# A change to a kernel

A Trainium2 kernel in Tile for eight cores. Each change is traced through the code before it is run; then its result is given, and at the end why.

## The inputs

From the reference program:

~~~python
D_MODEL = 1024
BATCH = 1
SEQ = 1024
DEPTH = 1
HEAD_DIM = 64
N_HEADS_A = 8
N_HEADS_B = 8
N_KV_B = 2
GQA_GROUP = N_HEADS_B // N_KV_B
D_A = N_HEADS_A * HEAD_DIM
D_B = N_HEADS_B * HEAD_DIM
D_KV_B = N_KV_B * HEAD_DIM
D_MIX = D_A + D_B
SPLITS = (D_A, 2 * D_A, 3 * D_A, 4 * D_A, 4 * D_A + D_B, 4 * D_A + D_B + D_KV_B, 4 * D_A + D_B + 2 * D_KV_B)
D_IN = 4 * D_A + 2 * D_B + 2 * D_KV_B
DIL_PATTERNS = ((128, 1), (512, 4), (2048, 16))
BLOCK = 128
GRID_W = 64
ROPE_THETA = 10000.0
N_BUCKETS = 32
MAX_DISTANCE = 1024
PLE_DIM = 256
EPS = 1e-6
NEG_INF = -1e30
kernel_name = "hybrid_dilated_gqa2drope_encoder_layer"
_drawn_inputs = setup_float32
def setup_float32(seed: int = 0) -> dict:
    key = jax.random.key(0)
    ks = jax.random.split(key, 13)
    f32 = jnp.float32
    x = jax.random.normal(ks[0], (BATCH, SEQ, D_MODEL), f32)
    p = jax.random.normal(ks[1], (DEPTH, BATCH, SEQ, PLE_DIM), f32)
    ln_g = 1.0 + 0.02 * jax.random.normal(ks[2], (DEPTH, D_MODEL), f32)
    w_in = jax.random.normal(ks[3], (DEPTH, D_MODEL, D_IN), f32) * D_MODEL ** -0.5
    qn_a = 1.0 + 0.02 * jax.random.normal(ks[4], (DEPTH, HEAD_DIM), f32)
    kn_a = 1.0 + 0.02 * jax.random.normal(ks[5], (DEPTH, HEAD_DIM), f32)
    qn_b = 1.0 + 0.02 * jax.random.normal(ks[6], (DEPTH, HEAD_DIM), f32)
    kn_b = 1.0 + 0.02 * jax.random.normal(ks[7], (DEPTH, HEAD_DIM), f32)
    w_out = jax.random.normal(ks[8], (DEPTH, D_MIX, D_MODEL), f32) * D_MIX ** -0.5
    w_ple = jax.random.normal(ks[9], (DEPTH, PLE_DIM, D_MODEL), f32) * PLE_DIM ** -0.5
    w_pgate = jax.random.normal(ks[10], (DEPTH, D_MODEL, D_MODEL), f32) * D_MODEL ** -0.5
    rel_bias = 0.5 * jax.random.normal(ks[11], (N_BUCKETS, N_HEADS_A), f32)
    return {"x": x, "p": p, "ln_g": ln_g, "w_in": w_in, "qn_a": qn_a, "kn_a": kn_a,
            "qn_b": qn_b, "kn_b": kn_b, "w_out": w_out, "w_ple": w_ple,
            "w_pgate": w_pgate, "rel_bias": rel_bias}
def setup_float32(seed=0):
    import zlib
    import numpy as np
    out = dict(_drawn_inputs(seed))
    spreads = {}
    factors = {'ln_g': 8.0,
     'qn_a': 8.0,
     'kn_a': 8.0,
     'qn_b': 8.0,
     'kn_b': 8.0,
     'rel_bias': 2.916,
     'p': 3.567,
     'w_ple': 3.582,
     'w_pgate': 5.101}
    for name, (base, spread) in spreads.items():
        noise = np.random.default_rng([zlib.crc32(name.encode()), seed]).standard_normal(out[name].shape)
        drawn = base * np.exp(spread * noise) if base else spread * noise
        out[name] = __import__('jax').numpy.asarray(drawn.astype(out[name].dtype))
    for name, factor in factors.items():
        out[name] = (out[name] * factor).astype(out[name].dtype)
    return out
def setup_inputs():
    return {k: jnp.asarray(v).astype(jnp.bfloat16) for k, v in setup_float32(0).items()}
~~~

## The kernel

This version passes the check below.

~~~python
import math
import numpy as np
from concourse import mybir, bass
from concourse.kernels.custom_comms.mesh import tile_mesh_alltoall_device, tile_mesh_allgather_device
F = mybir.ActivationFunctionType
A = mybir.AluOpType
X = mybir.AxisListType
ET = mybir.EngineType
BF = mybir.dt.bfloat16
FH = mybir.dt.float16
F32 = mybir.dt.float32
CORES = ("core_a", "core_b", "hbm")
EPS = 1e-6
MASK = -60000.0
GROUPS = [list(range(8))]
def input_shard_spec():
    return {"rel_bias": (None, CORES)}
def _bucket(rel):
    n = np.abs(rel)
    nf = np.maximum(n, 8).astype(np.float32)
    large = 8 + (np.log(nf / np.float32(8)) / np.float32(math.log(1024 / 8)) * np.float32(8)).astype(np.int32)
    large = np.minimum(large, 15)
    return np.where(rel > 0, 16, 0) + np.where(n < 8, n, large)
def _bias_const():
    o = np.zeros((33, 4, 512), np.float32)
    i = np.arange(512) - 255
    for s in range(4):
        d = i if s < 2 else -i
        if s % 2 == 0:
            c = (np.abs(d) <= 64).astype(int)
        else:
            c = (np.abs(d) <= 64).astype(int) + (d % 4 == 0)
            d = 4 * d
        o[_bucket(d), s, np.arange(512)] = 1.0
        o[32, s] = np.where(c > 0, np.log(np.maximum(c, 1)), MASK)
    return o.reshape(33, 2048).astype(np.float16)
def _rope_const():
    n = 16
    inv = (10000.0 ** (-np.arange(n, dtype=np.float32) / n)).astype(np.float32)
    t = np.arange(1024)
    ang = np.concatenate([(t // 64)[:, None] * inv, (t % 64)[:, None] * inv], -1).astype(np.float32)
    out = np.stack([np.cos(ang), np.sin(ang)], 1)
    return out.reshape(8, 128, 2, 32).transpose(1, 2, 0, 3).reshape(128, 512).astype(np.float16)
def kernel(tc, ins, outs):
    nc = tc.nc
    pid = nc.sync.partition_id()
    pidv = nc.vector.partition_id()
    x = ins["x"][0]
    w = ins["w_in"][0]
    V, S, G, T = nc.vector, nc.scalar, nc.gpsimd, nc.tensor
    eye = np.eye(128, dtype=np.float32)
    ident_c = nc.inline_tensor(np.concatenate([eye, eye[::-1]], 1).astype(np.float16), name="ident_c")
    rope_c = nc.inline_tensor(_rope_const(), name="rope_c")
    bias_c = nc.inline_tensor(_bias_const(), name="bias_c")
    bvec_d = nc.dram_tensor("bvec_d", [4, 512], FH)
    v_d = nc.dram_tensor("v_d", [1024, 65], FH)
    with tc.sbuf_pool(name="cst", bufs=1) as cst, tc.sbuf_pool(name="wk", bufs=2) as wk, \
            tc.psum_pool(name="pA", bufs=3) as pA, tc.psum_pool(name="pS", bufs=2) as pS, \
            tc.manual_schedule(engines={ET.PE, ET.Activation, ET.DVE, ET.SP}):
        def big():
            return pA.tile([128, 1024], F32, name="a")
        idj = cst.tile([128, 256], FH, name="idj")
        ident, anti = idj[:, 0:128], idj[:, 128:256]
        gl = cst.tile([8, 128], BF, name="gl")
        xT = cst.tile([128, 8, 1024], BF, name="xT")
        wraw = cst.tile([128, 8, 8, 64], BF, name="wraw")
        wv = w.rearrange("(k p) n -> p k n", p=128)
        def load_w(eng, c, js, me):
            mq = me // 4
            offs = [me * 64, me * 64 + 2048, me * 64 + 512, mq * 64 + 2560,
                    me * 64 + 1024, me * 64 + 1536, mq * 64 + 2688, me * 64 + 2816]
            ks = slice(4 * c, 4 * c + 4)
            for j in js:
                eng.dma_start(out=wraw[:, ks, j, :], in_=wv[:, ks, bass.ds(offs[j], 64)])
        G.dma_start(out=gl[:], in_=ins["ln_g"][0].rearrange("(k p) -> k p", p=128))
        rbb = cst.tile([32, 1], BF, name="rbb")
        G.dma_start(out=rbb[:], in_=ins["rel_bias"][:, :])
        ms_, mg_ = nc.scalar.partition_id(), nc.gpsimd.partition_id()
        S.dma_start(out=idj[:], in_=ident_c[:])
        bias_s = cst.tile([33, 2048], FH, name="bias_s")
        S.dma_start(out=bias_s[:], in_=bias_c[:])
        rope = cst.tile([128, 2, 8, 32], FH, name="rope")
        gbc = cst.tile([128, 2, 64], BF, name="gbc")
        ga2 = cst.tile([64, 2], BF, name="ga2")
        load_w(nc.sync, 0, range(3), pid)
        load_w(S, 0, range(3, 6), ms_)
        load_w(G, 0, range(6, 8), mg_)
        for k in range(8):
            nc.sync.dma_start_transpose(out=xT[:, k, :], in_=x[:, k * 128:(k + 1) * 128])
        for c in range(2):
            if c == 1:
                load_w(S, c, range(4), ms_)
                load_w(G, c, range(4, 8), mg_)
            else:
                G.dma_start(out=gbc[:, 0, :], in_=ins["qn_b"][0:1, :].broadcast_to([128, 64]))
                G.dma_start(out=gbc[:, 1, :], in_=ins["kn_b"][0:1, :].broadcast_to([128, 64]))
                G.dma_start(out=rope[:].rearrange("p a b c -> p (a b c)"), in_=rope_c[:])
        G.dma_start(out=ga2[:, 0:1], in_=ins["qn_a"][0:1, :].rearrange("a d -> d a"))
        G.dma_start(out=ga2[:, 1:2], in_=ins["kn_a"][0:1, :].rearrange("a d -> d a"))
        dum = cst.tile([1, 2], F32, name="dum")
        wz = cst.tile([128, 512], BF, name="wz")
        V.memset(wz[:], 0.0)
        V.memset(dum[:], 1.0)
        S.activation(dum[:, 0:1], dum[:, 0:1], F.Sqrt)
        ones = cst.tile([128, 1], BF, name="ones")
        V.memset(ones[:], 1.0)
        rb = cst.tile([33, 1], FH, name="rb")
        V.memset(rb[:], 1.0)
        warm0 = big()
        def heat(n, warm=None):
            warm = warm if warm is not None else warm0
            for _ in range(n):
                T.matmul(warm[:, 0:512], wz[:, 0:128], wz[:], start=True, stop=True)
        heat(7)
        V.tensor_copy(rb[0:32, :], rbb[:])
        identb = cst.tile([128, 128], BF, name="identb")
        V.tensor_copy(identb[:], ident)
        lg = cst.tile([128, 8], F32, name="lg")
        lgp = pS.tile([128, 8], BF, name="s")
        T.transpose(lgp[:], gl[:], identb[0:8, 0:8])
        V.tensor_copy(lg[:], lgp[:])
        brow = cst.tile([1, 2048], FH, name="brow")
        heat(3)
        for j in range(2):
            bp = big()
            for h in range(2):
                T.matmul(bp[0:1, h * 512:(h + 1) * 512], rb[:], bias_s[:, j * 1024 + h * 512:j * 1024 + (h + 1) * 512], start=True, stop=True)
            V.tensor_copy(brow[:, j * 1024:(j + 1) * 1024], bp[0:1, :])
        heat(16)
        nc.sync.dma_start(out=bvec_d[:].rearrange("a b -> (a b)").unsqueeze(0), in_=brow[:])
        strips = cst.tile([128, 4, 384], FH, name="strips")
        bsrc = bvec_d[0:1, 0:384]
        nc.sync.dma_start(out=strips[:], in_=bass.AP(bsrc.tensor, bsrc.offset, [[1, 128], [512, 4], [1, 384]]))
        gsc = cst.tile([128, 2, 64], F32, name="gsc")
        G.tensor_scalar(gsc[:, 0, :], gbc[:, 0, :], 0.125, None, A.mult)
        G.tensor_copy(gsc[:, 1, :], gbc[:, 1, :])
        gsw = cst.tile([128, 2, 64], F32, name="gsw")
        gv = gsc[:].rearrange("p a (b c) -> p (a b) c", c=2)
        gw = gsw[:].rearrange("p a (b c) -> p (a b) c", c=2)
        G.tensor_scalar(gw[:, :, 0:1], gv[:, :, 1:2], -1.0, None, A.mult)
        G.tensor_copy(gw[:, :, 1:2], gv[:, :, 0:1])
        RC = cst.tile([128, 8, 2, 64], FH, name="RC")
        RS = cst.tile([128, 8, 2, 64], FH, name="RS")
        for j in range(2):
            for c in range(2):
                for dst, tb, gg in ((RC, 0, gsc), (RS, 1, gsw)):
                    d = dst[:, :, j, :].rearrange("p t (d c) -> p t d c", c=2)[:, :, :, c]
                    g1 = gg[:, j:j + 1, :].rearrange("p o (d c) -> p o d c", c=2)[:, :, :, c]
                    G.tensor_tensor(d, rope[:, tb], g1.broadcast_to([128, 8, 32]), A.mult)
        qA = cst.tile([128, 1024], FH, name="qA")
        kA = cst.tile([128, 1024], FH, name="kA")
        qB = cst.tile([128, 1024], FH, name="qB")
        kB = cst.tile([128, 1024], FH, name="kB")
        vg = cst.tile([128, 8, 2, 130], FH, name="vg")
        wt = cst.tile([128, 8, 512], FH, name="wt")
        epx = cst.tile([128, 4, 2], F32, name="epx")
        rx = cst.tile([128, 8], F32, name="rx")
        rt = cst.tile([128, 4, 8], F32, name="rt")
        ssq = cst.tile([128, 8, 4], F32, name="ssq")
        qk = cst.tile([128, 8, 4, 64], FH, name="qk")
        gA = cst.tile([64, 1], F32, name="gA")
        pj = [None] * 8
        bigs = []
        for t in range(3):
            b = big()
            bigs.append(b[:])
            pj[2 * t], pj[2 * t + 1] = b[:, 0:512], b[:, 512:1024]
        def proj(i, k):
            T.matmul(pj[i], xT[:, k, i * 128:(i + 1) * 128], wt[:, k, :], start=(k == 0), stop=(k == 7))
        mp = pS.tile([128, 8], F32, name="s")
        p6 = pS.tile([128, 512], F32, name="s")
        pj[6] = p6[:]
        for k in range(8):
            V.tensor_scalar(wt[:, k, :], wraw[:, k].rearrange("p a b -> p (a b)"), lg[:, k:k + 1], None, A.mult)
            sqx = wk.tile([128, 1024], BF, name="sqx")
            S.activation(sqx[:], xT[:, k, :], F.Square)
            for i in range(4):
                proj(i, k)
            for i in range(8):
                T.matmul(mp[:, i:i + 1], sqx[:, i * 128:(i + 1) * 128], ones[:], start=(k == 0 and i == 0), stop=(k == 7), skip_group_check=True)
        for t in (qA, kA):
            V.memset(t[64:128, :], 0.0)
        for t in (qB, kB):
            V.memset(t[0:64, :], 0.0)
        V.memset(kA[64:65, :], 1.0)
        V.memset(kB[0:1, :], 1.0)
        V.memset(vg[:, :, :, 64:65], 2.0)
        V.scalar_tensor_tensor(gA[:], ga2[:, 0:1], 0.125, ga2[:, 1:2], A.mult, A.mult)
        V.tensor_scalar(rx[:], mp[:], 1.0 / 1024, EPS, A.mult, A.add)
        V.tensor_scalar(epx[:].rearrange("p t u -> p (t u)"), rx[:], EPS, None, A.mult)
        def s1(t):
            sq = wk.tile([128, 2, 256], F32, name="sq")
            if t < 3:
                S.activation(sq[:], bigs[t].rearrange("p (u c) -> p u c", u=2)[:, :, 0:256], F.Square)
            else:
                for u in range(2):
                    S.activation(sq[:, u, :], pj[6 + u][:, 0:256], F.Square)
            return sq
        def s2(t, sq):
            V.tensor_reduce(ssq[:, 2 * t:2 * t + 2, :], sq[:].rearrange("p u (h d) -> p u h d", d=64), X.X, A.add)
        def eps_sqrt(a, b):
            V.scalar_tensor_tensor(rt[:, a:b, :].rearrange("p t (u h) -> p (t u) h", u=2), ssq[:, 2 * a:2 * b, :], 1.0 / 64,
                                   epx[:, a:b, :].rearrange("p t u -> p (t u)").unsqueeze(2).broadcast_to([128, 2 * (b - a), 4]), A.mult, A.add)
            S.activation(rt[:, a:b, :], rt[:, a:b, :], F.Sqrt)
            V.reciprocal(rt[:, a:b, :], rt[:, a:b, :])
        def s3(t):
            sl = slice(2 * t, 2 * t + 2)
            fac = rt[:, t, :].rearrange("p (u h) -> p u h", u=2).unsqueeze(3).broadcast_to([128, 2, 4, 64])
            if t < 3:
                V.tensor_tensor(qk[:, sl], bigs[t].rearrange("p (u c) -> p u c", u=2)[:, :, 0:256].rearrange("p u (h d) -> p u h d", d=64), fac, A.mult)
            else:
                for u in range(2):
                    V.tensor_tensor(qk[:, 6 + u], pj[6 + u][:, 0:256].rearrange("p (h d) -> p h d", d=64), fac[:, u], A.mult)
            qb = qk[:, sl].rearrange("p u (j b) d -> p (u j) b d", b=2)[:, :, 1, :]
            qbc = qb.rearrange("p a (d c) -> p a d c", c=2)
            t1 = wk.tile([128, 4, 64], FH, name="t1")
            t2 = wk.tile([128, 4, 64], FH, name="t2")
            rc = RC[:, sl].rearrange("p u j d -> p (u j) d")
            rs = RS[:, sl].rearrange("p u j (d c) -> p (u j) d c", c=2)
            G.tensor_tensor(t1[:], qb, rc, A.mult)
            for c in range(2):
                G.tensor_tensor(t2[:].rearrange("p a (d c) -> p a d c", c=2)[:, :, :, c], qbc[:, :, :, 1 - c], rs[:, :, :, c], A.mult)
            G.tensor_tensor(qb, t1[:], t2[:], A.add)
        def vcopy(t):
            for i in (2 * t, 2 * t + 1):
                S.activation(vg[:, i].rearrange("p b (j d) -> p (b j) d", d=65)[:, :, 0:64],
                             pj[i][:, 256:512].rearrange("p (b d) -> p b d", d=64), F.Copy, scale=rx[:, i:i + 1])
        def s4a(pool, t0, n, keng):
            tp = pool.tile([64, 2, 256 * n], FH, name="a" if pool is pA else "s")
            for j in range(2):
                for u in range(2 * n):
                    T.transpose(tp[:, j, u * 128:(u + 1) * 128], qk[:, 2 * t0 + u, 2 * j, :], ident)
            cs = slice(t0 * 256, (t0 + n) * 256)
            V.tensor_scalar(qA[0:64, cs], tp[:, 0, :], gA[:], None, A.mult)
            if keng is S:
                S.copy(kA[0:64, cs], tp[:, 1, :])
            else:
                V.tensor_copy(kA[0:64, cs], tp[:, 1, :])
        def s4b(t):
            tp = pS.tile([128, 2, 256], FH, name="s")
            for j in range(2):
                for u in range(2):
                    T.transpose(tp[:, j, u * 128:(u + 1) * 128], qk[:, 2 * t + u, 2 * j:2 * j + 2].rearrange("p b d -> p (b d)"), ident)
            cs = slice(t * 256, (t + 1) * 256)
            S.copy(qB[64:128, cs], tp[64:128, 0, :])
            S.copy(kB[64:128, cs], tp[64:128, 1, :])
        def tail(i):
            for k in range(8):
                proj(i, k)
        S.activation(rx[:], rx[:], F.Sqrt)
        sq0 = s1(0)
        sq1 = s1(1)
        tail(4)
        tail(5)
        s2(0, sq0)
        V.reciprocal(rx[:], rx[:])
        s2(1, sq1)
        eps_sqrt(0, 2)
        vcopy(0)
        s3(0)
        s3(1)
        vcopy(1)
        tail(6)
        s4a(pA, 0, 2, S)
        p7 = pS.tile([128, 512], F32, name="s")
        pj[7] = p7[:]
        tail(7)
        sq2 = s1(2)
        s2(2, sq2)
        eps_sqrt(2, 3)
        s3(2)
        s4a(pA, 2, 1, V)
        sq3 = s1(3)
        vcopy(2)
        s2(3, sq3)
        eps_sqrt(3, 4)
        s3(3)
        vcopy(3)
        S.activation(dum[:, 1:2], dum[:, 1:2], F.Exp)
        heat(10, big())
        s4a(pA, 3, 1, V)
        wo = cst.tile([128, 8, 1024], BF, name="wo")
        nc.sync.dma_start(out=wo[0:64], in_=ins["w_out"][0, 0:512].rearrange("(k p) n -> p k n", p=64))
        nc.sync.dma_start(out=wo[64:128], in_=ins["w_out"][0, 512:1024].rearrange("(k p) n -> p k n", p=64))
        nc.sync.dma_start(out=v_d[:].rearrange("(i p) c -> p i c", p=128), in_=vg[:, :, 0, 0:65])
        vcl = cst.tile([128, 2, 4, 65], FH, name="vcl")
        nc.sync.dma_start(out=vcl[:].rearrange("p g r c -> p g (r c)"), in_=v_d[:].rearrange("(g p r) c -> p g (r c)", g=2, r=4))
        wp = cst.tile([128, 2, 1024], BF, name="wp")
        nc.sync.dma_start(out=wp[:], in_=ins["w_ple"][0].rearrange("(k p) n -> p k n", p=128))
        pr = cst.tile([128, 256], BF, name="pr")
        for h in range(2):
            nc.sync.dma_start(out=pr[h * 64:(h + 1) * 64, :], in_=ins["p"][0, 0, bass.ds(pid * 64 + h * 512, 64), :])
        wg = cst.tile([128, 8, 1024], BF, name="wg")
        nc.sync.dma_start(out=wg[:], in_=ins["w_pgate"][0].rearrange("(k p) n -> p k n", p=128))
        sg = cst.tile([128, 8, 2, 64], FH, name="sg")
        mA = cst.tile([128, 2, 8], FH, name="mA")
        mB = cst.tile([128, 8], FH, name="mB")
        m1n = cst.tile([1, 1024], F32, name="m1n")
        y = cst.tile([128, 8, 2, 64], BF, name="y")
        yT = cst.tile([128, 8, 128], BF, name="yT")
        rden = cst.tile([128, 2, 8], F32, name="rden")
        PA = cst.tile([128, 2, 8, 256], FH, name="PA")
        accs = cst.tile([65, 1024], BF, name="accs")
        def window(i):
            return min(max(128 * i - 64, 0), 768)
        def units(pat, g):
            out = []
            for n in range(4):
                i = 4 * g + n
                if pat == 0:
                    s = window(i)
                    out.append((slice(128 * i, 128 * i + 128), slice(s, s + 256), s - 128 * i + 128))
                else:
                    r, h = i // 2, i % 2
                    out.append((slice(r + 512 * h, r + 512 * h + 509, 4), slice(r, r + 1021, 4), 128 - 128 * h))
            return out
        def band(pat, g, rev, lhs, rhs, kk):
            sp = big()
            us = units(pat, g)
            for b in range(2):
                x0, x1 = us[2 * b][2], us[2 * b + 1][2]
                st = strips[:, 2 * rev + pat, x0:x0 + 256]
                st = bass.AP(st.tensor, st.offset, [list(st.ap[0]), [x1 - x0, 2], [1, 256]])
                T.matmul(sp[:, b * 512:(b + 1) * 512], anti, st, start=True, stop=False, skip_group_check=True)
                for n in (2 * b, 2 * b + 1):
                    T.matmul(sp[:, n * 256:(n + 1) * 256], lhs[0:kk, us[n][0]], rhs[0:kk, us[n][1]], start=False,
                             stop=(n % 2 == 1), skip_group_check=True)
            return sp
        def a_p1(pat, g):
            sp = band(pat, g, 0, qA, kA, 64)
            V.tensor_reduce(mA[:, pat, 4 * g:4 * g + 4], sp[:].rearrange("p (a b) -> p a b", a=4), X.X, A.max)
        def a_p2(pat, g):
            sp = band(pat, g, 1, kA, qA, 128)
            S.activation(PA[:, pat, 4 * g:4 * g + 4, :].rearrange("p a b -> p (a b)"), sp[:], F.Exp)
        def m_row(dst, cols):
            for n in range(cols.shape[1]):
                T.matmul(dst[:, n * 128:(n + 1) * 128], cols[:, n:n + 1], ident, start=True, stop=True)
        def b_p1(i):
            sp = big()
            for h in range(2):
                T.matmul(sp[:, h * 512:(h + 1) * 512], qB[64:128, i * 128:(i + 1) * 128], kB[64:128, h * 512:(h + 1) * 512], start=True, stop=True)
            V.tensor_reduce(mB[:, i:i + 1], sp[:], X.X, A.max)
        def b_row(h):
            mp = pS.tile([1, 512], F32, name="s")
            m_row(mp, mB[:, 4 * h:4 * h + 4])
            S.mul(qB[0:1, h * 512:(h + 1) * 512], mp[:], -1.0)
        def b_p2(h, P, jj):
            sp = big()
            for u in range(2):
                j = 2 * jj + u
                T.matmul(sp[:, u * 512:(u + 1) * 512], kB[:, j * 128:(j + 1) * 128], qB[:, h * 512:(h + 1) * 512], start=True, stop=True)
            S.activation(P[:, 2 * jj:2 * jj + 2, :].rearrange("p a b -> p (a b)"), sp[:], F.Exp)
        def finish(b, h, po):
            r4 = rden[:, b, 4 * h:4 * h + 4]
            V.reciprocal(r4, po[:, :, 64:65].rearrange("p a b -> p (a b)"))
            for n in range(4):
                i = 4 * h + n
                V.scalar_tensor_tensor(y[:, i, b, :], po[:, n, 0:64], rden[:, b, i:i + 1], sg[:, i, b, :], A.mult, A.mult)
        def b_pv(h, P):
            po = pS.tile([128, 4, 65], F32, name="s")
            for n in range(4):
                for j in range(8):
                    T.matmul(po[:, n, :], P[:, j, n * 128:(n + 1) * 128], vg[:, j, 1, 0:65], start=(j == 0), stop=(j == 7))
            finish(1, h, po)
        def a_pv():
            acc = big()
            started = set()
            def mm(c0, c1, step, lhsT, rhs):
                bank = c0 // 512
                T.matmul(acc[0:65, c0:c1:step], lhsT, rhs, start=(bank not in started), stop=True, skip_group_check=True)
                started.add(bank)
            for i in range(8):
                r, g = i // 2, i % 2
                for b in range(2):
                    mm(512 * b + r, 512 * b + r + 509, 4, vcl[:, g, r, :], PA[:, 1, i, b * 128:(b + 1) * 128])
            for j in range(8):
                s = window(j)
                cuts = [s] + [c for c in (512,) if s < c < s + 256] + [s + 256]
                for c0, c1 in zip(cuts, cuts[1:]):
                    mm(c0, c1, 1, vg[:, j, 0, 0:65], PA[:, 0, j, c0 - s:c1 - s])
            V.tensor_copy(accs[:, 0:512], acc[0:65, 0:512])
            S.copy(accs[:, 512:1024], acc[0:65, 512:1024])
        def a_fin(h):
            po = pS.tile([128, 4, 66], BF, name="s")
            for n in range(4):
                i = 4 * h + n
                T.transpose(po[:, n, 0:65], accs[:, i * 128:(i + 1) * 128], identb[0:65, 0:65])
            finish(0, h, po)
        def y_t(h):
            yp = pS.tile([128, 4, 128], BF, name="s")
            for n in range(4):
                T.transpose(yp[:, n, :], y[:, 4 * h + n].rearrange("p a b -> p (a b)"), identb[:])
            V.tensor_copy(yT[:, 4 * h:4 * h + 4, :], yp[:])
        yr = [cst.tile([128, 8, 64], BF, name=f"yr{h}") for h in range(2)]
        og = [cst.tile([64, 8, 1024], BF, name=f"og{h}") for h in range(2)]
        for h in range(2):
            V.tensor_copy(yr[h][:, 0, 0:4], rx[:, 0:4])
            V.tensor_copy(og[h][:, 0, 0:4], rx[0:64, 0:4])
        a_p1(0, 0)
        a_p1(0, 1)
        a_p1(1, 0)
        s4b(0)
        s4b(1)
        a_p1(1, 1)
        mp1 = big()
        m_row(mp1[0:1, :], mA[:, 0, :])
        S.mul(m1n[:], mp1[0:1, :], -1.0)
        s4b(2)
        s4b(3)
        b_p1(0)
        mp23 = big()
        m_row(mp23[0:1, :], mA[:, 1, :])
        V.scalar_tensor_tensor(qA[64:65, :].rearrange("a (p r) -> a r p", r=4), mp23[0:1, :].rearrange("a (r p) -> a r p", r=4), -1.0,
                               m1n[:].rearrange("a (p r) -> a r p", r=4), A.mult, A.min)
        b_p1(1)
        b_p1(2)
        a_p2(0, 0)
        a_p2(0, 1)
        b_p1(3)
        a_p2(1, 0)
        a_p2(1, 1)
        b_row(0)
        gview = vg[:, :, :, 65:129].rearrange("p a b c -> p (a b) c")
        sgv = sg[:].rearrange("p a b c -> p (a b) c")
        S.activation(sgv, gview, F.Tanh, scale=0.5)
        G.tensor_scalar(sgv, sgv, 1.0, None, A.add)
        G.tensor_tensor(sgv, sgv, gview, A.mult)
        PB = [wk.tile([128, 8, 512], FH, name="PB") for _ in range(2)]
        b_p1(4)
        b_p2(0, PB[0], 0)
        a_pv()
        b_p2(0, PB[0], 1)
        b_p1(5)
        a_fin(0)
        b_p2(0, PB[0], 2)
        b_p1(6)
        b_p2(0, PB[0], 3)
        a_fin(1)
        b_p1(7)
        b_pv(0, PB[0])
        y_t(0)
        b_row(1)
        for jj in range(4):
            b_p2(1, PB[1], jj)
        pT = cst.tile([128, 2, 128], BF, name="pT")
        pp = pS.tile([128, 2, 128], BF, name="s")
        for k in range(2):
            T.transpose(pp[:, k, :], pr[:, k * 128:(k + 1) * 128], identb[:])
        V.tensor_copy(pT[:], pp[:])
        ple = cst.tile([128, 8, 128], F32, name="ple")
        pl = big()
        for m in range(8):
            for k in range(2):
                T.matmul(pl[:, m * 128:(m + 1) * 128], wp[:, k, m * 128:(m + 1) * 128], pT[:, k, :], start=(k == 0), stop=(k == 1))
        V.tensor_scalar(ple[:].rearrange("p a b -> p (a b)"), pl[:], 0.5, None, A.mult)
        def a2a(h):
            tile_mesh_alltoall_device(tc, yr[h][:], yT[:, 4 * h:4 * h + 4, :].rearrange("p a b -> p (a b)").rearrange("p (s f) -> p s f", s=8),
                                      replica_groups=GROUPS)
        def x1(h):
            xo = pS.tile([128, 8, 64], F32, name="s")
            for m in range(8):
                for r in range(8):
                    T.matmul(xo[:, m, :], wo[:, r, m * 128:(m + 1) * 128], yr[h][:, r, :], start=(r == 0), stop=(r == 7))
            x1b = wk.tile([128, 8, 64], BF, name="x1b")
            V.tensor_tensor(x1b[:], xo[:], xT[:, :, bass.ds(pidv * 64 + h * 512, 64)], A.add)
            return x1b
        def gate(h, x1b):
            gp = pS.tile([128, 8, 64], F32, name="s")
            for m in range(8):
                for k in range(8):
                    T.matmul(gp[:, m, :], wg[:, k, m * 128:(m + 1) * 128], x1b[:, k, :], start=(k == 0), stop=(k == 7))
            th = wk.tile([128, 8, 64], F32, name="th")
            S.activation(th[:], gp[:], F.Tanh, scale=0.5)
            o = wk.tile([128, 8, 64], BF, name="o")
            V.scalar_tensor_tensor(o[:], th[:], 1.0, ple[:, :, h * 64:(h + 1) * 64], A.add, A.mult)
            return o
        def final(h, x1b, o):
            op = big()
            for m in range(8):
                T.matmul(op[0:64, m * 128:(m + 1) * 128], x1b[:, m, :], identb[:], start=True, stop=False)
                T.matmul(op[0:64, m * 128:(m + 1) * 128], o[:, m, :], identb[:], start=False, stop=True)
            ob = wk.tile([64, 1024], BF, name="ob")
            S.copy(ob[:, 0:512], op[0:64, 0:512])
            V.tensor_copy(ob[:, 512:1024], op[0:64, 512:1024])
            tile_mesh_allgather_device(tc, og[h][:], ob[:], "R p f -> S p R f", replica_groups=GROUPS)
            nc.sync.dma_start(out=outs[0][0, h * 512:(h + 1) * 512].rearrange("(r p) f -> p r f", p=64), in_=og[h][:])
        a2a(0)
        xb0 = x1(0)
        b_pv(1, PB[1])
        y_t(1)
        a2a(1)
        o0 = gate(0, xb0)
        final(0, xb0, o0)
        xb1 = x1(1)
        o1 = gate(1, xb1)
        final(1, xb1, o1)
~~~

## The check

Each version is built for the chip and then run in the instruction-level simulator with its race detector on. The run must end, and the outputs must be finite and agree with the reference within bounds. A version can fail by a data race, a semaphore race, a deadlock, NaN or inf, wrong values, a read of memory that it has not written, or a refusal by the build. The simulator fills memory that was never written with NaN and refuses most reads of bytes that still belong to an earlier tile. Tile gives a tile its slot at its first write; tiles of one tag take their slots in the order in which the code first writes them, while other ready work may be reordered; a deadlock over slots is found when the kernel is built.

## Change 1, to the kernel above

~~~diff
--- before.py
+++ after.py
@@ -190,14 +190,14 @@
         V.tensor_scalar(epx[:].rearrange("p t u -> p (t u)"), rx[:], EPS, None, A.mult)
         def s1(t):
             sq = wk.tile([128, 2, 256], F32, name="sq")
-            if t < 3:
-                S.activation(sq[:], bigs[t].rearrange("p (u c) -> p u c", u=2)[:, :, 0:256], F.Square)
-            else:
-                for u in range(2):
-                    S.activation(sq[:, u, :], pj[6 + u][:, 0:256], F.Square)
+            S.activation(sq[:], bigs[t].rearrange("p (u c) -> p u c", u=2)[:, :, 0:256], F.Square)
             return sq
         def s2(t, sq):
             V.tensor_reduce(ssq[:, 2 * t:2 * t + 2, :], sq[:].rearrange("p u (h d) -> p u h d", d=64), X.X, A.add)
+        def s12(i):
+            sq = wk.tile([128, 2, 256], F32, name="sq")
+            S.activation(sq[:, 0, :], pj[i][:, 0:256], F.Square)
+            return lambda: V.tensor_reduce(ssq[:, i, :], sq[:, 0, :].rearrange("p (h d) -> p h d", d=64), X.X, A.add)
         def eps_sqrt(a, b):
             V.scalar_tensor_tensor(rt[:, a:b, :].rearrange("p t (u h) -> p (t u) h", u=2), ssq[:, 2 * a:2 * b, :], 1.0 / 64,
                                    epx[:, a:b, :].rearrange("p t u -> p (t u)").unsqueeze(2).broadcast_to([128, 2 * (b - a), 4]), A.mult, A.add)
@@ -259,32 +259,27 @@
         vcopy(0)
         s3(0)
         s3(1)
+        sq2 = s1(2)
         vcopy(1)
+        s2(2, sq2)
+        eps_sqrt(2, 3)
+        s3(2)
         tail(6)
         s4a(pA, 0, 2, S)
+        r6 = s12(6)
+        vcopy(2)
         p7 = pS.tile([128, 512], F32, name="s")
         pj[7] = p7[:]
         tail(7)
-        sq2 = s1(2)
-        s2(2, sq2)
-        eps_sqrt(2, 3)
-        s3(2)
-        s4a(pA, 2, 1, V)
-        sq3 = s1(3)
-        vcopy(2)
-        s2(3, sq3)
+        r6()
+        s4a(pA, 2, 1, S)
+        r7 = s12(7)
+        r7()
         eps_sqrt(3, 4)
         s3(3)
-        vcopy(3)
-        S.activation(dum[:, 1:2], dum[:, 1:2], F.Exp)
-        heat(10, big())
-        s4a(pA, 3, 1, V)
         wo = cst.tile([128, 8, 1024], BF, name="wo")
         nc.sync.dma_start(out=wo[0:64], in_=ins["w_out"][0, 0:512].rearrange("(k p) n -> p k n", p=64))
         nc.sync.dma_start(out=wo[64:128], in_=ins["w_out"][0, 512:1024].rearrange("(k p) n -> p k n", p=64))
-        nc.sync.dma_start(out=v_d[:].rearrange("(i p) c -> p i c", p=128), in_=vg[:, :, 0, 0:65])
-        vcl = cst.tile([128, 2, 4, 65], FH, name="vcl")
-        nc.sync.dma_start(out=vcl[:].rearrange("p g r c -> p g (r c)"), in_=v_d[:].rearrange("(g p r) c -> p g (r c)", g=2, r=4))
         wp = cst.tile([128, 2, 1024], BF, name="wp")
         nc.sync.dma_start(out=wp[:], in_=ins["w_ple"][0].rearrange("(k p) n -> p k n", p=128))
         pr = cst.tile([128, 256], BF, name="pr")
@@ -300,6 +295,7 @@
         yT = cst.tile([128, 8, 128], BF, name="yT")
         rden = cst.tile([128, 2, 8], F32, name="rden")
         PA = cst.tile([128, 2, 8, 256], FH, name="PA")
+        vcl = cst.tile([128, 2, 4, 65], FH, name="vcl")
         accs = cst.tile([65, 1024], BF, name="accs")
         def window(i):
             return min(max(128 * i - 64, 0), 768)
@@ -327,7 +323,7 @@
                              stop=(n % 2 == 1), skip_group_check=True)
             return sp
         def a_p1(pat, g):
-            sp = band(pat, g, 0, qA, kA, 64)
+            sp = band(pat, g, 0, qA, kA, 128)
             V.tensor_reduce(mA[:, pat, 4 * g:4 * g + 4], sp[:].rearrange("p (a b) -> p a b", a=4), X.X, A.max)
         def a_p2(pat, g):
             sp = band(pat, g, 1, kA, qA, 128)
@@ -338,7 +334,7 @@
         def b_p1(i):
             sp = big()
             for h in range(2):
-                T.matmul(sp[:, h * 512:(h + 1) * 512], qB[64:128, i * 128:(i + 1) * 128], kB[64:128, h * 512:(h + 1) * 512], start=True, stop=True)
+                T.matmul(sp[:, h * 512:(h + 1) * 512], qB[:, i * 128:(i + 1) * 128], kB[:, h * 512:(h + 1) * 512], start=True, stop=True)
             V.tensor_reduce(mB[:, i:i + 1], sp[:], X.X, A.max)
         def b_row(h):
             mp = pS.tile([1, 512], F32, name="s")
@@ -397,6 +393,15 @@
             V.tensor_copy(yr[h][:, 0, 0:4], rx[:, 0:4])
             V.tensor_copy(og[h][:, 0, 0:4], rx[0:64, 0:4])
         a_p1(0, 0)
+        s4a(pA, 3, 1, S)
+        vcopy(3)
+        nc.sync.dma_start(out=v_d[:].rearrange("(i p) c -> p i c", p=128), in_=vg[:, :, 0, 0:65])
+        nc.sync.dma_start(out=vcl[:].rearrange("p g r c -> p g (r c)"), in_=v_d[:].rearrange("(g p r) c -> p g (r c)", g=2, r=4))
+        gview = vg[:, :, :, 65:129].rearrange("p a b c -> p (a b) c")
+        sgv = sg[:].rearrange("p a b c -> p (a b) c")
+        S.activation(sgv, gview, F.Tanh, scale=0.5)
+        G.tensor_scalar(sgv, sgv, 1.0, None, A.add)
+        G.tensor_tensor(sgv, sgv, gview, A.mult)
         a_p1(0, 1)
         a_p1(1, 0)
         s4b(0)
@@ -404,9 +409,9 @@
         a_p1(1, 1)
         mp1 = big()
         m_row(mp1[0:1, :], mA[:, 0, :])
-        S.mul(m1n[:], mp1[0:1, :], -1.0)
         s4b(2)
         s4b(3)
+        S.mul(m1n[:], mp1[0:1, :], -1.0)
         b_p1(0)
         mp23 = big()
         m_row(mp23[0:1, :], mA[:, 1, :])
@@ -415,33 +420,30 @@
         b_p1(1)
         b_p1(2)
         a_p2(0, 0)
+        b_p1(3)
         a_p2(0, 1)
-        b_p1(3)
         a_p2(1, 0)
+        b_p1(4)
+        b_row(0)
         a_p2(1, 1)
-        b_row(0)
-        gview = vg[:, :, :, 65:129].rearrange("p a b c -> p (a b) c")
-        sgv = sg[:].rearrange("p a b c -> p (a b) c")
-        S.activation(sgv, gview, F.Tanh, scale=0.5)
-        G.tensor_scalar(sgv, sgv, 1.0, None, A.add)
-        G.tensor_tensor(sgv, sgv, gview, A.mult)
         PB = [wk.tile([128, 8, 512], FH, name="PB") for _ in range(2)]
-        b_p1(4)
+        b_p1(5)
         b_p2(0, PB[0], 0)
+        b_p1(6)
+        b_p2(0, PB[0], 1)
+        b_p1(7)
         a_pv()
-        b_p2(0, PB[0], 1)
-        b_p1(5)
+        b_p2(0, PB[0], 2)
+        b_p2(0, PB[0], 3)
+        b_row(1)
         a_fin(0)
-        b_p2(0, PB[0], 2)
-        b_p1(6)
-        b_p2(0, PB[0], 3)
         a_fin(1)
-        b_p1(7)
+        b_p2(1, PB[1], 0)
         b_pv(0, PB[0])
+        b_p2(1, PB[1], 1)
+        b_p2(1, PB[1], 2)
         y_t(0)
-        b_row(1)
-        for jj in range(4):
-            b_p2(1, PB[1], jj)
+        b_p2(1, PB[1], 3)
         pT = cst.tile([128, 2, 128], BF, name="pT")
         pp = pS.tile([128, 2, 128], BF, name="s")
         for k in range(2):
~~~

### Trace

1. The hunks in order.
 - `s1` loses its `t < 3` branch. `s12(i)` is new: it writes half of an `sq` tile (wk, two slots) and returns a reduce into `ssq[:, i, :]`.
 - The middle section is reordered: `s1(2)`, `s2(2)`, `eps_sqrt(2, 3)` and `s3(2)` move before `tail(6)`, and `s12(6)` and `s12(7)` replace `s1(3)`. `vcopy(3)`, `s4a(pA, 3, 1, ..)`, the `v_d`/`vcl` DMAs, the dummy Exp and `heat(10, big())` leave this place.
 - `vcl` is created later.
 - `a_p1` contracts over 128 rows, and `b_p1` over all rows of `qB`/`kB`.
 - After `a_p1(0, 0)` come `s4a(pA, 3, 1, S)`, `vcopy(3)`, the two DMAs and the `sg` chain.
 - `S.mul(m1n..)` moves after `s4b(3)`.
 - The attention tail is reordered: `b_p1`, `b_row`, `a_pv`, `b_p2`, `a_fin`, `b_pv`, `y_t`.

2. `sq` slots. The order of first writes is sq0, sq1, sq2, the tile of `s12(6)`, the tile of `s12(7)`. With two slots, sq2 needs `s2(0, sq0)`, `s12(6)` needs `s2(1, sq1)`, and `s12(7)` needs `s2(2, sq2)`. Each reduce stands earlier on Vector than the ACT write that waits for it. Is the unwritten half `sq[:, 1, :]` read? The lambda reads only `sq[:, 0, :]`, viewed as [128,4,64], into a [128,4] slice of `ssq`. Rows 6 and 7 are both filled before `eps_sqrt(3, 4)` reads `ssq[:, 6:8, :]`.

3. Is any PSUM source read early? `s1(2)` reads `bigs[2]`, which `tail(4)` and `tail(5)` finish, and both come before it. `s12(6)` follows `tail(6)`, and `s12(7)` follows `tail(7)`. `s3(3)` still reads `pj[6]` and `pj[7]`, both live at that point.

4. Tag "s" slots. mp and p6 hold both slots. p7 takes mp's slot at `tail(7)`; mp's last reader is `V.tensor_scalar(rx[:], mp[:], ...)`, far earlier. The next "s" tile is in `s4b(0)`. Could it precede a reader of p6 or p7? The readers are `s12(6)`, `s12(7)`, `s3(3)` and `vcopy(3)`. The last of them now stands after `a_p1(0, 0)`, but still before `s4b(0)`, so the slots are freed by instructions already queued.

5. Tag "a" slots, three of them. The s4a tile for 0 takes the slot of `bigs[0]`, after `vcopy(0)` and `s3(0)`. The s4a tile for 2 takes that of `bigs[1]`, whose readers `s1(1)`, `s3(1)` and `vcopy(1)` are all earlier. `a_p1(0, 0)` takes that of the first s4a tile, whose V and S copies are earlier. The s4a tile for 3 takes that of `bigs[2]`, whose readers `s1(2)`, `s3(2)` and `vcopy(2)` all precede it.
 A middle trip: `a_p1(1,1)`, `mp1`, `b_p1(0)`, `mp23`, `b_p1(1)`. `b_p1(1)` reuses mp1, whose only reader, `S.mul(m1n..)`, now follows the s4b copies yet precedes `b_p1(0)`. At the end: `b_p1(7)`, `acc`, `b_p2(0,..,2)`, `b_p2(0,..,3)`; each tile's reader is written in the same helper. No slot waits on a later instruction.

6. Does `a_p1(0, 0)` read columns of `qA`/`kA` not yet written? The s4a calls before it cover 0:512 and 512:768. With pat 0, g 0 the units are i=0..3: q columns 0:512, and k windows starting at 0, 64, 192, 320. The last window is 320:576, below 768. Columns 768:1024 arrive from `s4a(pA, 3, 1, S)`, ahead of `a_p1(0, 1)`, whose windows reach 1024, and of pattern 1, whose stride-4 slices reach 1021. The gap is exactly safe.

7. `a_p1` with 128 rows. Rows 64:128 of both tiles are memset to 0 and `kA[64:65]` to 1. If `qA` row 64 already held the row maximum, the score would shift. It is written by the `scalar_tensor_tensor` on mp23, after all four `a_p1` calls, so during them row 64 gives 0*1. Rows 65:127 give 0*0. The values stay the same and no unwritten row is read.

8. `b_p1` over 128 rows. `qB[0:64]` is 0, `kB[0:64]` is 0 except row 0, which is 1. `b_row(0)` writes `qB[0:1, 0:512]` after `b_p1(4)`. `b_p1(0..3)` read columns 0:512 and are earlier; `b_p1(4..7)` read 512:1024. `b_row(1)` writes 512:1024 only after `b_p1(7)`. Row 0 therefore contributes 0 in every trip. `b_row(0)` uses mB columns 0:4, complete at `b_p1(3)`; `b_row(1)` uses 4:8, complete at `b_p1(7)`.

9. `vg` consumers. `vcopy(3)` precedes the `v_d` store, the `vcl` load and the Tanh over `gview`. Column 64 has its earlier memset of 2.0. The store and load keep their order; they now sit behind the wo, wp, pr and wg loads on SP, none of which depends on them. `a_pv` reads `vcl` much later, after all four `a_p2` calls. The two G operations on `sg` touch SBUF only, which the Trainium skill requires of GpSimd. `a_fin` reads `sg` after them.

10. Later order. `b_p2(0, PB[0], 0)` follows `b_row(0)`, and `b_p2(1, PB[1], 0)` follows `b_row(1)`. `PB` has two slots for two tiles. `b_pv(0)` follows all four `b_p2(0)` calls. `y_t(0)` follows `a_fin(0)` and `b_pv(0)`, so both head halves of y are written. `b_pv(1)` is unchanged and follows `b_p2(1, PB[1], 3)`.
 "s" tiles here (b_row, a_fin, b_pv, y_t) each have their readers inside the helper.

11. Are there bank conflicts from the moved reads, such as ACT `vcopy(2)` beside Vector `s3(2)` on `bigs[2]`? The Trainium skill says two engines in one bank and quadrant collide, reads included. Tile orders same-bank accesses of two engines within a tensor, and program order runs the same way on the PE, ACT and Vector queues, so no cycle follows. Different live tiles lie in different banks.

12. Removed items. The dummy Exp only touched `dum[:, 1:2]`, read nowhere else. `heat(10, big())` wrote a tile nobody reads. Sqrt, Tanh and Exp remain ordinary activations; only table switches change. SBUF totals do not grow, since `vcl` is merely created later.

13. Weighing: no fault emerged. The riskiest new access is `a_p1(0, 0)` ahead of the last s4a, closed by `return min(max(128 * i - 64, 0), 768)`, which stops at column 576. Next is the full-height `b_p1`, closed by `b_row(1)` standing after `b_p1(7)`. The forecast is that the version passes.

Verdict before the run: it passes the check (chance of passing: 88 in 100).

### Result

The version passed the check.

## Why change 1 passed

A near version read memory that it had not written, or went out of bounds:

~~~text
concourse.bass_interp.WorkerFailure: Worker process crashed during simulation: 1 (exit code 1), 2 (exit code 1), 3 (exit code 1), 4 (exit code 1), 5 (exit code 1), 6 (exit code 1), 7 (exit code 1), 8 (exit code 1)
Worker 1 raised RuntimeError: Attempt to read data for sbuf tensor vg_233 (id: 31) accessed memory that's partially uninitialized
(The other workers' errors are in this exception's `raised`, and on stderr.)
~~~

From that version to this one:

~~~diff
--- before.py
+++ after.py
@@ -281,7 +281,4 @@
         nc.sync.dma_start(out=wo[0:64], in_=ins["w_out"][0, 0:512].rearrange("(k p) n -> p k n", p=64))
         nc.sync.dma_start(out=wo[64:128], in_=ins["w_out"][0, 512:1024].rearrange("(k p) n -> p k n", p=64))
-        nc.sync.dma_start(out=v_d[:].rearrange("(i p) c -> p i c", p=128), in_=vg[:, :, 0, 0:65])
-        vcl = cst.tile([128, 2, 4, 65], FH, name="vcl")
-        nc.sync.dma_start(out=vcl[:].rearrange("p g r c -> p g (r c)"), in_=v_d[:].rearrange("(g p r) c -> p g (r c)", g=2, r=4))
         wp = cst.tile([128, 2, 1024], BF, name="wp")
         nc.sync.dma_start(out=wp[:], in_=ins["w_ple"][0].rearrange("(k p) n -> p k n", p=128))
@@ -299,4 +296,5 @@
         rden = cst.tile([128, 2, 8], F32, name="rden")
         PA = cst.tile([128, 2, 8, 256], FH, name="PA")
+        vcl = cst.tile([128, 2, 4, 65], FH, name="vcl")
         accs = cst.tile([65, 1024], BF, name="accs")
         def window(i):
@@ -398,4 +396,6 @@
         s4a(pA, 3, 1, S)
         vcopy(3)
+        nc.sync.dma_start(out=v_d[:].rearrange("(i p) c -> p i c", p=128), in_=vg[:, :, 0, 0:65])
+        nc.sync.dma_start(out=vcl[:].rearrange("p g r c -> p g (r c)"), in_=v_d[:].rearrange("(g p r) c -> p g (r c)", g=2, r=4))
         gview = vg[:, :, :, 65:129].rearrange("p a b c -> p (a b) c")
         sgv = sg[:].rearrange("p a b c -> p (a b) c")
~~~

It could most easily have broken at the store `nc.sync.dma_start(out=v_d[:].rearrange("(i p) c -> p i c", p=128), in_=vg[:, :, 0, 0:65])`, which reads all eight row blocks of `vg`. Blocks 6 and 7 get columns 0:64 only from `vcopy(3)`, through `for i in (2 * t, 2 * t + 1):`, and the change moves that call behind `a_p1(0, 0)`. Column 64 alone has an earlier writer, the memset to 2.0. What keeps the version right is that the store and the `vcl` load moved along and stand directly after `vcopy(3)`.

The near version left the store and load behind the `w_out` loads, ahead of `vcopy(3)`. In the order the code gives, the store then had no earlier writer of columns 0:64 of blocks 6 and 7 to depend on. The message says that `vg_233` was read while "partially uninitialized". It does not name the reader, but the store is the only reader of `vg` among the lines that differ, and the Tanh over `gview` already followed `vcopy(3)` there.

The deciding rule comes from the code's order of writer and reader, and the message confirms it: a read ordered before its writer meets unwritten bytes. A chip run of the near version is not run.

The trace in hindsight. The forecast was right. Step 9 decided it: "`vcopy(3)` precedes the `v_d` store, the `vcl` load and the Tanh". It closes exactly what the near version broke, though step 13 ranks other accesses as riskiest.

Step 6 has one false number: "stride-4 slices reach 1021". `slice(r, r + 1021, 4)` with r up to 3 has its last index at 1023. The conclusion stands, because `s4a(pA, 3, 1, S)` fills 768:1024 before pattern 1.

The slot counts of steps 2, 4 and 5 and the windows of step 6 (0, 64, 192, 320, ending at 576) recount as written. The pass agrees with steps 7 and 8, that the added rows contribute zero. No step rested on left-out lines.

To carry over. When a change delays the producer of some blocks of a buffer, list every reader of the whole buffer, DMA stores included, and check that each one now stands after the delayed write.
